# A change to a kernel

A Trainium2 kernel in raw Bass. Each change is traced through the code before it is run; then its result is given, and at the end why.

## The inputs

From the reference program:

~~~python
D_MODEL = 1024
BATCH = 1
SEQ = 256
DEPTH = 2
CTX_LEN = 256
GRID_W = 64
HEAD_DIM = 64
NA_WIDTH = D_MODEL // 2
NA_HEADS = NA_WIDTH // HEAD_DIM
NA_WIN_ROWS = 8
NA_WIN_COLS = 16
NA_QCB = 16
NA_KCB = 32
RW_WIDTH = D_MODEL // 4
RW_HEADS = RW_WIDTH // HEAD_DIM
RW_DECAY_RANK = 64
RW_A_RANK = 64
RW_GATE_RANK = 128
RW_LORA = RW_DECAY_RANK + RW_A_RANK + RW_GATE_RANK
RW_IN = 3 * RW_WIDTH + 2 * RW_LORA
RW_GN_EPS = 64e-5
CV_WIDTH = D_MODEL // 4
CV_CONV_LEN = 31
MIX_WIDTH = NA_WIDTH + RW_WIDTH + CV_WIDTH
IN_WIDTH = 3 * NA_WIDTH + RW_IN + 2 * CV_WIDTH
D_FF = 2816
N_EXPERTS = 8
TOP_K = 2
D_FF_EXPERT = 3584
MOE_BLOCK = 128
N_DENSE_LAYERS = (DEPTH + 1) // 2
N_MOE_LAYERS = DEPTH // 2
RMS_EPS = 1e-6
LN_EPS = 1e-5
D_MIX = D_MODEL
N_Q_HEADS = 8
N_KV_HEADS = 2
GQA_GROUP = N_Q_HEADS // N_KV_HEADS
ATTN_W = N_Q_HEADS * HEAD_DIM
KV_W = N_KV_HEADS * HEAD_DIM
N_SG_HEADS = 4
SG_W = N_SG_HEADS * HEAD_DIM
SG_CHUNK = 128
N_CONV_GROUPS = 4
CONV_K = 3
Q_BLOCK = 128
def setup_inputs(seed=0):
    out = dict(first_inputs(seed))
    for name, value in second_inputs(seed + 1).items():
        if name != "x":
            out[name + "_2"] = value
    return out
def setup_inputs(seed=0):
    import zlib
    import numpy as np
    out = dict(_drawn_inputs(seed))
    spreads = {}
    factors = {'norm1_g': 4.32,
     'na_rpb': 8.0,
     'rw_w2': 3.552,
     'rw_k_k': 3.847,
     'rw_k_a': 3.358,
     'rw_gn_g': 5.64,
     'rw_gn_b': 5.291,
     'cv_dw_b': 4.106,
     'cv_ln_g': 8.0,
     'cv_ln_b': 6.199,
     'norm1_g_2': 3.796,
     'q_norm_g_2': 86.993,
     'k_norm_g_2': 83.574,
     'sg_norm_g_2': 45.24,
     'norm2_g_2': 19.362,
     'norm2_g': 3.282,
     'sg_b_2': 4.489}
    for name, (base, spread) in spreads.items():
        noise = np.random.default_rng([zlib.crc32(name.encode()), seed]).standard_normal(out[name].shape)
        drawn = base * np.exp(spread * noise) if base else spread * noise
        out[name] = jnp.asarray(drawn.astype(out[name].dtype))
    for name, factor in factors.items():
        out[name] = (out[name] * factor).astype(out[name].dtype)
    return out
~~~

## The kernel

This version passes the check below. Parts that the changes do not touch are left out, as marked.

~~~python
from contextlib import ExitStack
import numpy as np
import concourse.bass as bass
from concourse import mybir
F32 = mybir.dt.float32
F32R = mybir.dt.float32r
ACT = mybir.ActivationFunctionType
ALU = mybir.AluOpType
AX = mybir.AxisListType
P = 128
D = 1024
KT = D // P
CTX, LAT = 256, 256
# ... lines 14 to 25 left out
NCH = T // CH
# ... lines 27 to 34 left out
for _name, _n in [("norm1_g", 8), ("norm2_g", 8), ("mod_b", 48), ("mu_prev", 10), ("mu_next", 10),
                  ("w0", 4), ("a0", 4), ("k_k", 2), ("k_a", 2), ("r_k", 2), ("gn_g", 2), ("gn_b", 2),
# ... lines 37 to 96 left out
    lo, _ = CON["eps"]
    for at, v in ((EPS_RMS, 1e-6), (EPS_LN, 1e-5), (EPS_GN, 64e-5), (EPS_KK, 1e-12)):
# ... lines 99 to 110 left out
    def one(self, name):
        assert self.names[self.i] == name, (self.names[self.i], name)
        self.i += 1
        return self.s.one()
    def at(self, name):
        return self.s.at(self.names.index(name) + 1)
# ... lines 117 to 119 left out
    def one(self, times=1):
        self.m += times
        return 1
    def at(self, k):
        return max(self.n + k, 0) if isinstance(k, int) else k + self.n
def build(nc, parts, xt_in, ct_in, con_in, par1_in, par2_in, lora_in, gate2_in, router_in, bias_in,
# ... lines 126 to 145 left out
    arena = sb("arena", ARENA)
# ... lines 147 to 163 left out
        def __init__(self, at=0, buf=None, size=ARENA):
# ... lines 165 to 202 left out
        for _ in range(count):
# ... lines 204 to 222 left out
    def split_high(act, high, n, m, i=None, times=1):
# ... lines 224 to 229 left out
        act.activation(high[:, m % depth, :], slots[:, n % RING, :], ACT.Copy).then_inc(w_high.h, w_high.one(times))
# ... lines 231 to 240 left out
    class Ahead:
# ... lines 242 to 244 left out
        def split_high(self, act):
            for j in range(self.count):
# ... lines 247 to 250 left out
                act.activation(self.high[:, j, :], slots[:, n % RING, :], ACT.Copy).then_inc(w_high.h, w_high.one())
# ... lines 252 to 264 left out
        def __init__(self, cols, at, buf=None):
# ... lines 266 to 277 left out
        def sum(self, pe, k, before=0):
# ... lines 279 to 282 left out
    class Normed:
# ... lines 284 to 303 left out
        def high(self, act, k):
# ... lines 305 to 310 left out
            else:
                c = slice(*self.cols)
                ins = act.activation(high[:, k, c], hT[:, k, c], ACT.Copy)
# ... lines 314 to 344 left out
    class Modulation:
# ... lines 346 to 379 left out
        def copy(self, act, m):
            act.wait_ge(used.h, self.first + 2 * m + 2)
            act.activation(self.rows[:, m % 2, :], bank(7)[:, 0:UNIT], ACT.Copy)\
                .then_inc(self.copied.h, self.copied.one())
# ... lines 384 to 403 left out
    def modulation(runs, ready, x_loaded, late, normed, next_high):
# ... lines 405 to 418 left out
        def _(act):
# ... lines 420 to 426 left out
            for m in range(mod.n // 2):
                mod.copy(act, m)
# ... lines 429 to 452 left out
    def project(tiles, tokens, which, high, after=None):
# ... lines 454 to 457 left out
        _, x_high, x_low = halves_of[which]
# ... lines 459 to 485 left out
        def _(pe):
# ... lines 487 to 511 left out
            for t in range(len(opening), len(tiles)):
# ... lines 513 to 521 left out
                if after:
                    after(pe, t)
# ... lines 524 to 529 left out
    class Taps:
# ... lines 531 to 533 left out
        def some(self, dve, count):
            tap, acc = S("cv_tap"), self.acc
            for t in range(self.next, min(self.next + count, CV_TAPS)):
                for i in range(2):
                    src = self.glu[:, i, self.lo_seq:2, t:t + CTX]
                    if t >= 1:
                        dve.wait_ge(tap.h, tap.at(2 * (t - 1) + i + 1))
                    wt = Q1(self.l, "cv_w", 2 * t + i)
                    if t == 0:
                        dve.tensor_scalar(acc[i], src, wt, Q1(self.l, "cv_b", i), ALU.mult, ALU.add).then_inc(tap.h, tap.one())
                    else:
                        dve.scalar_tensor_tensor(acc[i], src, wt, acc[i], ALU.mult, ALU.add).then_inc(tap.h, tap.one())
            self.next = min(self.next + count, CV_TAPS)
    def attention(pairs, q, k, v, scale, k_tile, v_col, at, mod):
# ... lines 548 to 607 left out
        def _(dve):
            def tops(i):
# ... lines 610 to 614 left out
                if bias is not None:
                    for h in range(2):
                        near = score_bank(i, h)[:, 0:LAT]
                        dve.tensor_tensor(near, near, bias[h], ALU.add).then_inc(b_ok.h, b_ok.one())
# ... lines 619 to 643 left out
        def _(act):
# ... lines 645 to 653 left out
            def copy_turned(i):
                g, j, nt = i // 2, i % 2, len(pairs[i][3])
                if g >= 1 and not j:
                    act.wait_ge(o_ok.h, o_ok.at(g))
                for h in range(2):
                    act.wait_ge(t_ok.h, t_ok.at(2 * i + h + 1))
                    act.activation(ptr[h][:, 0:nt, j * P:(j + 1) * P], v3(bank(4 + h)[:, 0:nt * P], nt), ACT.Copy)\
                        .then_inc(c_ok.h, c_ok.one())
            for i in range(N + 2):
# ... lines 663 to 666 left out
                if i and i <= N and i % 4 == 0:
                    mod.copy(act, i // 4 - 1)
        end_phase()
    def out_project(cols, next_high_buf, n_parts=4):
# ... lines 671 to 674 left out
        def after(pe, t):
            if t == 3:
                pe.wait_ge(added.h, added.at(2))
            if t >= 3:
                stat.sum(pe, t - 3)
            if t == len(tiles) - 1:
                for k in range(t - 2, KT):
                    stat.sum(pe, k)
        tile_done, free, next_high, next_low = project(tiles, Halved(), "mix",
                                                       Arena(12288).take_split(3 * PART, 3), after)
# ... lines 685 to 714 left out
    def feed_forward(kind, n_units, c0, residual, tokens, behind=None, stat=None, next_high=None, taps=None, last=False):
# ... lines 716 to 722 left out
        _, x_high, x_low = halves_of["h"]
# ... lines 724 to 820 left out
        def _(act):
# ... lines 822 to 824 left out
            def body(U, i, times):
                act.wait_ge(used.h, per(i, 6, gate_of(U)))
                act.wait_ge(ac.h, ac.at(per(i, 2, U + 1)))
                if kind == "conv":
                    for h in range(2):
# ... lines 830 to 833 left out
                        for j in range(2):
                            bk = (gate_bank(U), up_bank(U))[h]
                            act.activation(cen[:, U % 2, (2 * h + j) * 256:(2 * h + j + 1) * 256],
                                                  bk[:, j * 256:(j + 1) * 256], ACT.Copy,
                                                  scale=taps(1, 22 * h + 2 * U + j)).then_inc(ce.h, ce.one())
# ... lines 839 to 847 left out
                act.activation(hid_high[:, U % 2, :], hid[:, U % 2, :], ACT.Copy).then_inc(hh.h, hh.one(times))
# ... lines 849 to 867 left out
        def _(dve):
# ... lines 869 to 876 left out
            def body(U, i, times):
# ... lines 878 to 880 left out
                if kind == "conv":
                    for h in range(2):
                        dve.wait_ge(ce.h, ce.at(4 * U + 2 * h + 2))
                        bk = (gate_bank(U), up_bank(U))[h]
                        for side in range(2):
                            if side:
                                dve.wait_ge(tq.h, tq.at(8 * U + 4 * h + 2))
                            for j in range(2):
# ... lines 889 to 891 left out
                                dve.scalar_tensor_tensor(o, q, taps(2 * side, 22 * h + 2 * U + j), o,
# ... lines 893 to 919 left out
    def wide_feed_forward(normed, residual, stat, next_high):
# ... lines 921 to 932 left out
        _, x_high, x_low = halves_of["h"]
# ... lines 934 to 1004 left out
        def _(act):
# ... lines 1006 to 1008 left out
            def halve(e):
# ... lines 1010 to 1012 left out
                act.activation(h_high[half_at(e)], hid[e % n_hid], ACT.Copy).then_inc(hh.h, hh.one())
# ... lines 1014 to 1087 left out
    def recurrence(l, us, at, taps, mod, mod_done, mod_here):
# ... lines 1089 to 1091 left out
        acc, cv_n = taps.acc, (2 - taps.lo_seq) * CTX
# ... lines 1093 to 1122 left out
        an = ["tanh0", "tanh1", "sgd0", "sgd1"]
        for d in range(2):
            an += [f"{x}{hp}{d}" for x in ("sw", "a") for hp in range(2)]
        an += ["ka00", "ka10", "root"] + [f"{x}{d}" for d in range(2) for x in ("ep", "pc", "en")]
        an += ["ka01", "ka11", "g0", "g1"]
        vn = ["kk0", "kk1", "sq", "tw0", "tw1", "kkc"] + [f"scan{x}" for x in pairs] + ["shift", "first", "inv"]
        for d in range(2):
            vn += [f"kd{d}", f"rk0{d}", f"rk1{d}"] + ["kkn0", "kkn1"] * (not d)
            vn += [f"{x}{hp}{d}" for x in ("z", "e", "r") for hp in range(2)] + [f"b1{d}", f"k{d}", f"b{d}"]
        pn = ["kksum", "w0", "w1", "g0", "g1", "kkinv"]
        A_, V_, P_ = Steps(S("rw_act"), an), Steps(S("rw_dve"), vn), Steps(S("rw_pe"), pn)
# ... lines 1134 to 1174 left out
        def _(act):
# ... lines 1176 to 1179 left out
            for d in range(2):
                act.wait_ge(P_.h, P_.at(f"w{d}"))
                for hp in range(2):
                    act.activation(ep[d][:, hp, :], W(d, hp), ACT.Sigmoid, bias=Q1(l, "w0", 2 * d + hp))\
# ... lines 1184 to 1204 left out
            mod.copy(act, mod_done)
            decays(0)
            decays(1)
            for m in (1, 2):
                mod.copy(act, mod_done + m)
            act.wait_ge(V_.h, V_.at("k0"))
            key_scale(1)
            mod.copy(act, mod_done + 3)
            for d in range(2):
                act.wait_ge(P_.h, P_.at(f"g{d}"))
                act.activation(gg[:, 2 * d:2 * d + 2, c0:T], v3(banks[:, 1024 * (1 - d):1024 * (2 - d)], 2)[:, :, 0:n], ACT.Copy)\
                    .then_inc(A_.h, A_.one(f"g{d}"))
            for m in range(4, mod_here):
                mod.copy(act, mod_done + m)
# ... lines 1219 to 1284 left out
                columns(d)
        end_phase()
        gb = Arena(tmp_at)
        lo = v3(us[:, 6:10, :].rearrange("p a b -> p (a b)"), 4)
        take = lambda: gb.take(512, 8)
        DT, DD, LL, D2, D2T, BS, KS, VS, GG_ = (take() for _ in range(9))
        E = [take() for _ in range(2)]
        MB = [take() for _ in range(2)]
        KM = [gb.take(1024).rearrange("p (i w t) -> p i w t", i=8, w=2) for _ in range(2)]
        X = gb.take(512, 2)
        conv = Arena(tmp_at)
        cv_sq, cv_root, cv_inv = conv.take(2 * cv_n, 2), conv.take(4), conv.take(4)
        bnP, bnV = Steps(S("bonus_pe"), ["s0", "s1", "s2"]), Steps(S("bonus_dve"), [f"v{hp}{d}" for d in range(2) for hp in range(2)] +
                                                                  [f"g{hp}{d}" for d in range(2) for hp in range(2)] + ["add"])
        assert gb.at <= GLU_AT
        D4, N1, D4T, D8 = DT, DT, DD, D2T
        lo8 = [v3(lo[:, i, :], 8) for i in range(4)]
        NTb, N2, INT_ = lo8[0], lo8[1], lo8[2]
        RH, UU = v3(lo[:, 3, 0:256], 4), v3(lo[:, 3, 256:512], 4)
        b8 = lambda i: v3(bank(i), 8)
        by_dir = lambda i, j: banks[:, 512 * i:512 * j].rearrange("p (d x) -> p d x", d=2)
        near = lambda of, region: by_dir(of, of + 2)[:, :, region * P:(region + 1) * P]
        RHS_U, BLOCKS, STATE, OUT = range(4)
        dirs = lambda x: x.rearrange("p (j d hp) t -> p d j (hp t)", j=2, d=2)
        step4 = lambda x: x.rearrange("p (d hp) t -> p d (hp t)", d=2)
        y_at = lambda s, j: 3 if j == 0 and s < NG - 1 else 5
        eye = C("eye64").rearrange("p (o t) -> p o t", o=1).broadcast_to((P, 8, CH))
        Y = us
        NG = NCH // 2
        seen = lambda g: l < DEPTH - 1 or g >= NG // 2
        pn, vn, an = [], ["x0"], []
        def tags_of(names, order, g):
            for x in order:
                if x[-1] in "01" and x[:-1] in ("rhs", "old", "w", "u", "dx", "xa", "xb", "y", "yx", "ya", "yb"):
                    if g and (x[0] != "y" or seen(g - 1)):
                        names.append(f"{x}_{g - 1}")
                elif g < NG and (x not in ("mb0", "mb1") or seen(g)):
                    names.append(f"{x}_{g}")
# ... lines 1323 to 1335 stand in the diff
        places = ("p1", "p2", "p3", "p4", "p5", "p6", "p7", "p8")[:4 * len(rest)]
        assert len(places) == 4 * len(rest)
        def fill_pe(pe, g, name):
            if g == 0 and name in places:
                mod.half(pe)
            if g == 1 and name == "p1":
                mod.last(pe)
        def fill_act(act, g, name):
            if g == 0 and name in places[3::4]:
                mod.copy(act, rest[places.index(name) // 4])
        @block.tensor
        def _(pe):
            def products(out, left, right):
                for i in range(8):
                    for h in hs:
                        mm = pe.matmul(out[h, i, :], left[h, i, :], right[h, i, :], start=True, stop=True)
                return mm
            def time_half(h, q):
                return hs[1 - hs.index(h)] if q >= 2 else h
            def items():
                for hp in range(2):
                    for d in range(2):
                        yield hp, d, 2 * d + hp
            def against_zr(keys, g, j):
                rows = 2 if seen(g) else 1
                for hp, d, q in items():
                    c, at = CHUNKS[d][2 * g + j], (2 * j + hp) * P
                    z_r = zr[:, q, c, 0:rows, :].rearrange("p w t -> p (w t)")
                    for h in hs:
                        mm = pe.matmul(bank(3 + d)[time_half(h, q), at:at + rows * CH], keys[h, q, c * CH:(c + 1) * CH], z_r[h],
                                       start=True, stop=True)
                return mm
            def turned(bank_of, at, of, g):
                for j in range(2):
                    for hp, d, q in items():
                        c, o = CHUNKS[d][2 * g + j], at + (2 * j + hp) * CH
                        for h in hs:
                            mm = pe.matmul(bank(bank_of[d])[time_half(h, q), o:o + CH], of(h, q, slice(c * CH, (c + 1) * CH)),
# ... lines 1374 to 1378 left out
            def rhs(s, j):
                old = v3(X[:, j, :], 4)
                if j or s:
                    pe.wait_ge(V_.h, V_.at(f"xb{1 - j}_{s if j else s - 1}"))
                else:
                    pe.wait_ge(V_.h, V_.at("x0"))
                before = (s, 0) if j else (s - 1, 1)
                if before[0] >= 0 and seen(before[0]) and y_at(*before) == 5:
                    pe.wait_ge(A_.h, A_.at(f"yb{before[1]}_{before[0]}"))
                pe.wait_ge(V_.h, V_.at(f"km1_{s}"))
                pe.wait_ge(A_.h, A_.at(f"vs_{s}"))
                def from_old(hp, d, q, start):
                    for h in hs:
                        mm = pe.matmul(bank(5 + d)[time_half(h, q), spot(d, RHS_U, hp)], zr[h, q, CHUNKS[d][2 * s + j], 0, :],
                                       old[h, q, :], start=start, stop=False)
                    return mm
                def from_values(hp, d, q):
                    for h in hs:
                        mm = pe.matmul(bank(5 + d)[h, spot(d, RHS_U, hp)], KM[s % 2][h, 4 * j + q, 0, :], VS[h, 4 * j + q, :],
                                       start=False, stop=hp == 1)
                    return mm
                for hp, d, q in items():
                    mm = from_old(hp, d, q, hp == 0)
                mm.then_inc(P_.h, P_.one(f"old{j}_{s}"))
                for hp in range(2):
                    from_values(hp, 0, hp)
                pe.wait_ge(P_.h, P_.at(f"old{j}_{s}"))
                for hp in range(2):
                    mm = from_values(hp, 1, 2 + hp)
                mm.then_inc(P_.h, P_.one(f"rhs{j}_{s}"))
            def apply(name, region, left, s, j):
                for hp, d, q in items():
                    for h in hs:
                        mm = pe.matmul(bank(5 + d)[h, spot(d, region, hp)], left[h, 4 * j + q, :], RH[h, q, :], start=True, stop=True)
                mm.then_inc(P_.h, P_.one(f"{name}{j}_{s}"))
            def solve_blocks(s, j):
                pe.wait_ge(V_.h, V_.at(f"e4_{s}"))
                pe.wait_ge(A_.h, A_.at(f"rhs{j}_{s}"))
                apply("w", BLOCKS, E[s % 2], s, j)
            def solve(s, j):
                pe.wait_ge(V_.h, V_.at(f"g_{s}"))
# ... lines 1420 to 1426 stand in the diff
                        for h in hs:
                            t = time_half(h, q)
                            mm = pe.matmul(bank(5 + d)[h, spot(d, STATE, hp)], left[t, i, :], right[t, q if first else i, :],
                                           start=first and hp == 0, stop=not first and hp == 1)
                mm.then_inc(P_.h, P_.one(f"dx{j}_{s}"))
            def outputs(s, j):
                if not seen(s):
                    return
                old, b = v3(X[:, j, :], 4), y_at(s, j)
                pe.wait_ge(V_.h, V_.at(f"xa{j}_{s}"))
                for hp, d, q in items():
                    for h in hs:
                        mm = pe.matmul(bank(b + d)[h, spot(d, OUT, hp)], old[h, q, :], zr[h, q, CHUNKS[d][2 * s + j], 1, :],
                                       start=hp == 0, stop=False)
                mm.then_inc(P_.h, P_.one(f"yx{j}_{s}"))
                def from_time(d, q, hp, left, right, last):
                    for h in hs:
                        t = time_half(h, q)
                        mm = pe.matmul(bank(b + d)[h, spot(d, OUT, hp)], left[t], right[t], start=False, stop=last)
                    return mm
                pe.wait_ge(P_.h, P_.at(f"yx{j}_{s}"))
                for hp, d, q in items():
                    from_time(d, q, hp, UU[:, q, :], MB[s % 2][:, 4 * j + q, :], False)
                for hp, d, q in items():
                    mm = from_time(d, q, hp, VS[:, 4 * j + q, :], KM[s % 2][:, 4 * j + q, 1, :], hp == 1)
                mm.then_inc(P_.h, P_.one(f"y{j}_{s}"))
            for g in range(NG):
                s = g - 1
                if g:
                    pe.wait_ge(A_.h, A_.at(f"bs_{s}"))
                for j in range(2):
                    for hp, d, q in items():
                        c, o = CHUNKS[d][2 * g + j], (2 * j + hp) * CH
                        for h in hs:
                            mm = pe.matmul(bank(d)[time_half(h, q), o:o + CH], zr[h, q, c, 0, :], bt[h, q, c * CH:(c + 1) * CH],
                                           start=True, stop=True)
                mm.then_inc(P_.h, P_.one(f"dl_{g}"))
                if g:
                    pe.wait_ge(V_.h, V_.at(f"g_{s}"))
                    pe.wait_ge(A_.h, A_.at(f"vs_{s}"))
                against_zr(bt, g, 0)
                against_zr(bt, g, 1).then_inc(P_.h, P_.one(f"zb_{g}"))
                if g:
                    rhs(s, 0)
                fill_pe(pe, g, "zb")
                pe.wait_ge(V_.h, V_.at(f"dt1_{g}"))
                products(b8(2), DD, DT)
                pe.wait_ge(V_.h, V_.at(f"l_{g}"))
                products(b8(1), DT, DD).then_inc(P_.h, P_.one(f"p1_{g}"))
                if g:
                    solve_blocks(s, 0)
                pe.wait_ge(V_.h, V_.at(f"mb1_{g}" if seen(g) else f"e1_{g}"))
                against_zr(kt, g, 0).then_inc(P_.h, P_.one(f"kb0_{g}"))
                fill_pe(pe, g, "p1")
                pe.wait_ge(V_.h, V_.at(f"d2_{g}"))
                pe.wait_ge(A_.h, A_.at(f"d2t_{g}"))
                products(b8(0), D2T, D2)
                products(b8(1), D2, D2T)
                products(b8(2), D2, E[g % 2]).then_inc(P_.h, P_.one(f"p2_{g}"))
                if g:
                    solve(s, 0)
# ... lines 1488 to 1496 stand in the diff
                fill_pe(pe, g, "p3")
                pe.wait_ge(V_.h, V_.at(f"e3_{g}"))
                pe.wait_ge(A_.h, A_.at(f"d8_{g}"))
                products(b8(2), D8, E[g % 2]).then_inc(P_.h, P_.one(f"p4_{g}"))
                if g:
                    pe.wait_ge(V_.h, V_.at(f"km1_{g}"))
                    outputs(s, 0)
                    rhs(s, 1)
                fill_pe(pe, g, "p4")
                pe.wait_ge(V_.h, V_.at(f"e4_{g}"))
                products(b8(0), LL, E[g % 2])
                products(b8(1), E[g % 2], LL).then_inc(P_.h, P_.one(f"p5_{g}"))
                if g:
                    solve_blocks(s, 1)
                fill_pe(pe, g, "p5")
                pe.wait_ge(V_.h, V_.at(f"nt_{g}"))
                pe.wait_ge(V_.h, V_.at(f"km1_{g}"))
                pe.wait_ge(A_.h, A_.at(f"n_{g}"))
                if g and seen(s):
                    pe.wait_ge(A_.h, A_.at(f"yb0_{s}"))
                products(b8(3), NTb, N1).then_inc(P_.h, P_.one(f"p6_{g}"))
# ... lines 1518 to 1524 stand in the diff
                fill_pe(pe, g, "p7")
                turned((0, 1), 0, lambda h, q, cs: bt[h, q, cs], g).then_inc(P_.h, P_.one(f"bs_{g}"))
                turned((2, 3), 0, lambda h, q, cs: kt[h, q, cs], g).then_inc(P_.h, P_.one(f"ks_{g}"))
                if g:
                    outputs(s, 1)
                pe.wait_ge(V_.h, V_.at(f"g_{g}"))
                pe.wait_ge(A_.h, A_.at(f"ks_{g}"))
                turned((3, 4), 256, lambda h, q, cs: us[h, 4 + q % 2, cs], g).then_inc(P_.h, P_.one(f"vs_{g}"))
                fill_pe(pe, g, "p8")
            for j in range(2):
                rhs(NG - 1, j)
                if not j:
                    pe.wait_ge(S("cv_tap").h, S("cv_tap").at(2 * CV_TAPS))
                    for i in range(2):
                        mm = pe.matmul(bank(3)[:, 0:cv_n], C("mean_cv"), flat(acc[i]), start=i == 0, stop=i == 1)
                    mm.then_inc(cvP.h, cvP.one("mean"))
                fill_pe(pe, NG, f"rhs{j}")
                solve_blocks(NG - 1, j)
                solve(NG - 1, j)
                if not j:
                    for hp in range(2):
                        mm = pe.matmul(bank(hp)[:, 0:n], C("head_sum"), bonus[0][:, hp, c0:T], start=True, stop=True)
                    mm.then_inc(bnP.h, bnP.one("s0"))
                    pe.matmul(bank(2)[:, 0:n], C("head_sum"), bonus[1][:, 0, c0:T], start=True, stop=True)\
                        .then_inc(bnP.h, bnP.one("s1"))
                fill_pe(pe, NG, f"u{j}")
                state(NG - 1, j)
                if not j:
                    pe.wait_ge(cvA.h, cvA.at("sq1"))
                    for b in range(cv_n // P):
                        for i in range(2):
                            mm = pe.matmul(bank(4)[:, b:b + 1], cv_sq[:, i, b * P:(b + 1) * P], C("mean_cv")[:, 0:1],
                                           start=i == 0, stop=i == 1)
                    mm.then_inc(cvP.h, cvP.one("var"))
                else:
                    pe.wait_ge(cvV.h, cvV.at("inv"))
                    for b in range(cv_n // P):
                        mm = pe.matmul(bank(3)[:, b * P:(b + 1) * P], cv_inv[:, b:b + 1].broadcast_to((P, P)), C("ident"),
                                       start=True, stop=True)
                    mm.then_inc(cvP.h, cvP.one("inv"))
                fill_pe(pe, NG, f"dx{j}")
                outputs(NG - 1, j)
                if not j:
                    pe.wait_ge(bnV.h, bnV.at("v00"))
                    pe.matmul(bank(0)[:, 0:n], C("head_sum"), bonus[1][:, 1, c0:T], start=True, stop=True)\
                        .then_inc(bnP.h, bnP.one("s2"))
                fill_pe(pe, NG, f"y{j}")
        @block.scalar
        def _(act):
            def out(name, of, g, b, o):
                act.wait_ge(P_.h, P_.at(f"{of}_{g}"))
                act.activation(o, b8(b), ACT.Copy).then_inc(A_.h, A_.one(f"{name}_{g}"))
            def rhs_out(s, j):
                act.wait_ge(P_.h, P_.at(f"rhs{j}_{s}"))
                act.activation(step4(RH), near(5, RHS_U), ACT.Copy).then_inc(A_.h, A_.one(f"rhs{j}_{s}"))
# ... lines 1580 to 1585 stand in the diff
                act.wait_ge(P_.h, P_.at(f"y{j}_{s}"))
                for d in range(2):
                    c = CHUNKS[d][2 * s + j]
                    act.activation(Y[:, 2 * d:2 * d + 2, c * CH:(c + 1) * CH], v3(near(y_at(s, j), OUT)[:, d, :], 2),
                                   ACT.Copy).then_inc(A_.h, A_.one(f"y{'ab'[d]}{j}_{s}"))
            def turned_out(name, g, first, at, o):
                act.wait_ge(P_.h, P_.at(f"{name}_{g}"))
                src = by_dir(first, first + 2)[:, :, at:at + 256].rearrange("p d (j x) -> p d j x", j=2)
                act.activation(dirs(o), src, ACT.Copy).then_inc(A_.h, A_.one(f"{name}_{g}"))
            for g in range(NG):
                s = g - 1
                if g:
                    rhs_out(s, 0)
                fill_act(act, g, "zb")
                out("d2t", "p1", g, 2, D2T)
                if g:
# ... lines 1602 to 1607 stand in the diff
                if g:
                    y_out(s, 0)
                    rhs_out(s, 1)
                fill_act(act, g, "p4")
                out("n", "p5", g, 1, N1)
# ... lines 1613 to 1618 stand in the diff
                turned_out("ks", g, 2, 0, KS)
                if g:
                    y_out(s, 1)
                turned_out("vs", g, 3, 256, VS)
                fill_act(act, g, "p8")
# ... lines 1624 to 1629 stand in the diff
                        .then_inc(cvA.h, cvA.one("root"))
                fill_act(act, NG, f"rhs{j}")
                fill_act(act, NG, f"u{j}")
                if not j:
                    for i in range(2):
                        act.wait_ge(cvV.h, cvV.at(f"d{i}"))
                        act.activation(cv_sq[:, i, :], flat(acc[i]), ACT.Square).then_inc(cvA.h, cvA.one(f"sq{i}"))
                fill_act(act, NG, f"dx{j}")
                y_out(NG - 1, j)
                fill_act(act, NG, f"y{j}")
            for i in range(2):
                act.wait_ge(cvV.h, cvV.at(f"g{i}"))
                act.activation(flat(acc[i]), flat(acc[i]), ACT.Silu).then_inc(cvA.h, cvA.one(f"o{i}"))
        @block.vector
        def _(dve):
            dve.memset(X[:, :, :], 0.0).then_inc(V_.h, V_.one("x0"))
            mzr = C("mask_zr").rearrange("p (q w t) -> p q w t", q=4, w=2)
            mdt = v3(C("mask_dt"), 4)
            zr_of = lambda d: bank(3 + d).rearrange("p (j hp w t) -> p j hp w t", j=2, hp=2, w=2)
            of_dir = lambda x, d: x.rearrange("p (j d hp) t -> p d j hp t", j=2, d=2)[:, d]
            of_step = lambda x, j, rows: x.rearrange("p (j d hp) w t -> p j d hp (w t)", j=2, d=2)[:, j, :, :, 0:rows * CH]
            per_dir = lambda x, d: x[:, 2 * d:2 * d + 2, :].rearrange("p (o hp) t -> p o hp t", o=1).broadcast_to((P, 2, 2, CH))
            wide = lambda name: C(name).rearrange("p (d o x) -> p d o x", d=2, o=1).broadcast_to((P, 2, 2, P))
            grams = by_dir(0, 2)[:, :, 0:256].rearrange("p d (j x) -> p d j x", j=2)
            def keys_out(g, j, rows):
                src = by_dir(3, 5).rearrange("p d (j hp x) -> p j d hp x", j=2, hp=2)[:, j, :, :, 0:rows * CH]
                mask = mzr.rearrange("p (d hp) w t -> p d hp (w t)", d=2)[:, :, :, 0:rows * CH]
                mult(of_step(KM[g % 2], j, rows), src, mask, f"km{j}_{g}")
            def mult(o, a, b, name):
                dve.tensor_tensor(o, a, b, ALU.mult).then_inc(V_.h, V_.one(name))
            def add(o, a, b, name):
                dve.tensor_tensor(o, a, b, ALU.add).then_inc(V_.h, V_.one(name))
            def copy(o, a, name):
                dve.tensor_copy(o, a).then_inc(V_.h, V_.one(name))
            def after(name):
# ... lines 1665 to 1673 stand in the diff
                own()
                add(step4(new), near(5, STATE), step4(old), f"xa{j}_{s}")
                own()
                for d in range(2):
                    c = CHUNKS[d][2 * s + j]
                    o = new[:, 2 * d:2 * d + 2, :]
                    ins = dve.tensor_tensor(o, o, pc[:, 2 * d:2 * d + 2, c:c + 1].broadcast_to((P, 2, CH)), ALU.mult)
                    if d:
                        ins.then_inc(V_.h, V_.one(f"xb{j}_{s}"))
            for g in range(NG):
                s, rows, e = g - 1, 2 if seen(g) else 1, E[g % 2]
                after(f"dl_{g}")
                mult(dirs(DD), grams, wide("mask_d"), f"d_{g}")
                after(f"zb_{g}")
                for d in range(2):
                    mult(of_dir(DT, d), zr_of(d)[:, :, :, 0, :], per_dir(mdt, d), f"dt{d}_{g}")
                mult(dirs(LL), grams, wide("mask_l"), f"l_{g}")
                own()
                add(e, DT, eye, f"e1_{g}")
# ... lines 1693 to 1699 stand in the diff
                keys_out(g, 0, rows)
                taps.some(dve, 1)
# ... lines 1702 to 1709 stand in the diff
                after(f"p3_{g}")
                own()
                add(e, b8(1), e, f"e3_{g}")
                if g:
                    state(s, 0)
                taps.some(dve, 1)
                after(f"p4_{g}")
                own()
                add(e, b8(2), e, f"e4_{g}")
                taps.some(dve, 1)
# ... lines 1720 to 1730 stand in the diff
                if g:
                    state(s, 1)
                taps.some(dve, 2)
                if g == 1:
                    mod.store(dve)
            assert taps.next == CV_TAPS
            for j in range(2):
                if not j:
                    dve.wait_ge(cvP.h, cvP.at("mean"))
# ... lines 1740 to 1746 stand in the diff
                state(NG - 1, j)
                for hp in range(2):
                    dve.wait_ge(bnP.h, bnP.at("s0" if not j else f"s{1 + hp}"))
                    sums = bank(hp if not j else 2 * (1 - hp))[:, 0:n]
                    dve.tensor_tensor(bonus[j][:, hp, c0:T], sums, v[:, hp, c0:T], ALU.mult).then_inc(bnV.h, bnV.one(f"v{hp}{j}"))
            dve.wait_ge(cvP.h, cvP.at("inv"))
            for i in range(2):
                dve.tensor_tensor(flat(acc[i]), flat(acc[i]), bank(3)[:, 0:cv_n], ALU.mult).then_inc(cvV.h, cvV.one(f"n{i}"))
            for i in range(2):
                dve.wait_ge(cvV.h, cvV.at(f"n{i}"))
                dve.tensor_scalar(flat(acc[i]), flat(acc[i]), Q1(l, "cv_g", i), Q1(l, "cv_beta", i), ALU.mult, ALU.add)\
                    .then_inc(cvV.h, cvV.one(f"g{i}"))
            dve.wait_ge(bnV.h, bnV.at("v11"))
            for d in range(2):
                for hp in range(2):
                    o = bonus[d][:, hp, c0:T]
                    dve.tensor_tensor(o, o, gg[:, 2 * d + hp, c0:T], ALU.mult).then_inc(bnV.h, bnV.one(f"g{hp}{d}"))
            dve.wait_ge(bnV.h, bnV.at("g11"))
            dve.tensor_tensor(bon[:, :, c0:T], bon[:, :, c0:T], bonus[1][:, :, c0:T], ALU.add).then_inc(bnV.h, bnV.one("add"))
        end_phase()
        return Y, gg, bon
    def norm_project(l, sums, cols, gate, next_high_buf):
        Y, gg, bon = sums
        lo, hi = cols
        n, nb, n_parts = hi - lo, (hi - lo) // P, 4
        high = Arena(12320).take_split(3 * PART, 3)
        fb = Arena(5120)
        dv, sq = fb.take(4 * n, 4), fb.take(4 * n, 4)
        small = Arena(4096)
        gn_root, gn_inv = small.take(4 * 8, 4), small.take(4 * 8, 4)
        head_cols = C("head_sum").rearrange("p (h f) -> p h f", h=2)[:, :, 0]
        over_head = lambda a: a.broadcast_to((P, DH))
        hs = [slice(0, DH), slice(DH, 2 * DH)]
        _, x_high, x_low = halves_of["mix"]
        order, rows = (0, 2, 1, 3), (0, 1, 2, 3, 6, 7, 4, 5)
        first = stream["got"]
        ready, added, stat = S("tile_ready"), S("x_residual"), Squares(cols, 0)
        ahead = Ahead(next_high_buf, n_parts, n_parts) if next_high_buf is not None else None
        P_ = Steps(S("gn_pe"), [f"m{q}" for q in order] + ["v0", "v2", "e0", "v1", "e2", "v3", "e1", "e3"])
        A_ = Steps(S("gn_act"), ["s0", "s2", "r0", "s1", "r2", "s3", "r1", "r3"])
        V_ = Steps(S("gn_dve"), ["d0", "d2", "d1", "d3", "i0", "i2", "g0", "b0", "add0", "i1", "g2", "b2", "o0",
# ... lines 1788 to 1862 left out
        def _(act):
            def row_high(k):
                if k in (4, 5):
                    act.wait_ge(V_.h, V_.at(f"o{k - 4}"))
                act.activation(x_high[:, k, lo:hi], mixT[:, k, lo:hi], ACT.Copy).then_inc(t_high.h, t_high.one())
# ... lines 1868 to 1977 left out
    def experts(l, normed):
# ... lines 1979 to 1981 left out
        at = a.at
# ... lines 1983 to 1991 left out
        V_ = Steps(S("route_dve"), ["lg"] + [f"{x}0" for x in ("m", "v", "w", "x", "o")] + ["l2"] +
                   [f"{x}1" for x in ("m", "v", "w", "x", "o")] + ["dif", "sel", "one", "inv", "g2", "s0", "s1", "s2",
                                                                 "key0", "key1", "cnt0", "cnt1", "passes", "tok0", "tok1"])
        A_ = Steps(S("route_act"), ["t0", "e", "t1"])
        P_ = Steps(S("route_pe"), ["lg", "t0", "t1", "pos"])
# ... lines 1997 to 2019 left out
        def _(act):
# ... lines 2021 to 2026 left out
            act.activation(tok_high[:, 0, :], banks[:, 2 * 512:4 * 512], ACT.Copy).then_inc(A_.h, A_.one("t0"))
# ... lines 2028 to 2030 left out
            act.activation(tok_high[:, 1, :], banks[:, 4 * 512:6 * 512], ACT.Copy).then_inc(A_.h, A_.one("t1"))
# ... lines 2032 to 2059 left out
            dve.tensor_scalar(st[6], st[3], 1.0, None, ALU.add).then_inc(V_.h, V_.one("one"))
# ... lines 2061 to 2277 left out
        def _(act):
            with act.Fori(0, passes_of(act)) as p:
                def split(m, i):
                    if m < 3 * N:
# ... lines 2282 to 2284 left out
                        act.activation(high[:, m % 3, :], slots[:, m % RING, :], ACT.Copy).then_inc(wh_ok.h, 1)
                def gathered_out(j, r, first_bank):
                    act.wait_ge(gathered.h, 2 * j + r + 1)
                    act.activation(xg_high[j % 2][:, r * 4:r * 4 + 4, :].rearrange("p k s -> p (k s)"),
                                   banks[:, first_bank * 512:(first_bank + 2) * 512], ACT.Copy).then_inc(xh_ok.h, 1)
                def sent_out(e):
                    act.wait_ge(turned.h, e + 1)
                    act.activation(slot_gate[e % 2], turn_bank(0)[:, LAT:LAT + 1], ACT.Copy)
                    act.activation(sent[e % 2], turn_bank(0)[:, 0:LAT], ACT.Copy).then_inc(tcop.h, 1)
# ... lines 2294 to 2299 left out
                def body(U, i, times):
# ... lines 2301 to 2310 left out
                    act.activation(hid_high[:, U % 2, :], turn_bank(U)[:, 0:256], ACT.Copy).then_inc(hh.h, 1)
# ... lines 2312 to 2389 left out
    def mixer_inputs(l, tokens):
# ... lines 2391 to 2397 left out
        at = a.at
# ... lines 2399 to 2410 left out
        def _(act):
            act.dma_start(bias, bias_in[l, :, :].rearrange("p (q k) -> p q k", k=LAT)).then_inc(b_in.h, 16)
            for t in range(len(tiles)):
                bk = bank(t % 8)
                act.wait_ge(*tile_done(t))
                if t < 4:
                    act.activation(q[:, t, first:T], bk[:, 0:T - first], ACT.Copy, scale=DH ** -0.5).then_inc(free["act"].h, free["act"].one())
                elif t < 8:
                    act.activation(k[:, t - 4, :], bk, ACT.Copy).then_inc(free["act"].h, free["act"].one())
                elif t < 16:
                    p, tok = divmod(t - 8, 4)
                    act.activation(v[:, tok, p * UNIT:(p + 1) * UNIT], bk[:, 0:UNIT], ACT.Copy).then_inc(free["act"].h, free["act"].one())
                elif t < 26:
                    act.activation(us[:, t - 16, :], bk, ACT.Copy, scale=scal[l][:, 32 + t - 16:33 + t - 16]).then_inc(own_part.h, own_part.one())
# ... lines 2425 to 2469 left out
        taps = Taps(l, glu, 0 if ctx_out else 1)
        mod = Modulation([(0, 16, 48), (1, 0, 16)] if l == 0 else [(1, 16, 48)])
        attention(pairs, q, k, v, 1.0, lambda tile: tile, lambda tile, half: tile * P + half * DH, at, mod)
        return recurrence(l, us, 10 * T, taps, mod, len(pairs) // 4, 6 if l == 0 else 5)
    second_high = Arena(12288).take_split(3 * PART, 3)
    def second_mixers(l, tokens, close):
# ... lines 2476 to 2490 left out
        _, x_high, x_low = halves_of["h"]
# ... lines 2492 to 2499 left out
        normal, swapped, turning, g_mean, g_root, g_inv, g_norm, g_turned, g_copied, g_mixed, g_out, taps, c_out = (
            S(f"m2_{x}") for x in ("normal", "swapped", "rotation", "g_mean", "g_root", "g_inv", "g_norm", "g_turned", "g_copied",
                                   "g_mixed", "g_out", "taps", "c_out"))
# ... lines 2503 to 2510 left out
        _, row_highs, row_lows = halves_of["mix"]
# ... lines 2512 to 2649 left out
        def _(act):
# ... lines 2651 to 2655 left out
            def tile_out(t):
# ... lines 2657 to 2668 left out
                act.activation(o, b[:, P if t in (5, 6) else 0:LAT], ACT.Copy).then_inc(copied.h, copied.one())
# ... lines 2670 to 2679 left out
            def copy_turned(i):
# ... lines 2681 to 2684 left out
                act.activation(ptr[:, :, :, j * P:(j + 1) * P], bank(4).rearrange("p (h t k) -> p h t k", h=2, t=2), ACT.Copy)\
                    .then_inc(c_ok.h, c_ok.one())
            def row_high(*rows):
                for k in rows:
                    done, i = (w_ok, k) if k < 4 else (g_out, k - 4) if k < 6 else (c_out, k - 6)
                    act.wait_ge(done.h, done.at(i + 1))
                    act.activation(row_highs[:, k, 0:CTX], mixT[:, k, 0:CTX], ACT.Copy).then_inc(r_high.h, r_high.one())
# ... lines 2692 to 2701 left out
            for i in range(N + 2):
                if i < N:
                    exp(i)
                if i == 0:
                    act.wait_ge(g_turned.h, g_turned.at(1))
                    act.activation(vnt.rearrange("p c n -> p (c n)"), bank(5), ACT.Copy).then_inc(g_copied.h, g_copied.one())
# ... lines 2708 to 2713 left out
                if i == 7:
                    act.wait_ge(loaded[next_part % RING].h, 16 * (next_part // RING + 1))
                    act.wait_ge(used.h, first + 7)
                    act.activation(high[:, 0, :], slots[:, next_part % RING, :], ACT.Copy).then_inc(w_high.h, w_high.one())
# ... lines 2718 to 2721 left out
        def _(dve):
# ... lines 2723 to 2794 left out
            for i in range(N + 5):
# ... lines 2796 to 2819 left out
                if 8 <= i <= 10:
# ... lines 2821 to 2823 left out
                    if tap:
                        dve.wait_ge(taps.h, taps.at(2 * tap))
                    for j in range(2):
# ... lines 2827 to 2829 left out
                        ins.then_inc(taps.h, taps.one())
                if i == 11:
                    dve.wait_ge(taps.h, taps.at(6))
# ... lines 2833 to 2942 left out
    for l in range(DEPTH):
# ... lines 2944 to 2949 left out
        feed_forward("conv", FF_UNITS, CTX, gated(False, 1), normed, stat=stat, next_high=second_high if stat else None,
                     taps=lambda tap, t, l=l: Q2(l, "ffn_w", 44 * tap + t), last=stat is None)
# ... lines 2952 to 2982 left out
def kernel(**i):
# ... lines 2984 to 3021 left out
    near = (c_at >= 0) & (c_at <= 30)
    for l in range(DEPTH):
        vec = dict(norm1_g="norm1_g", norm2_g="norm2_g", mod_b="mod_b", mu_prev="rw_mu_prev", mu_next="rw_mu_next",
                   w0="rw_w0", a0="rw_a0", k_k="rw_k_k", k_a="rw_k_a", r_k="rw_r_k", gn_g="rw_gn_g", gn_b="rw_gn_b",
# ... lines 3026 to 3033 left out
        b = np.where(near, b, np.float32(0))
# ... lines 3035 to 3051 left out
~~~

## The check

Each version is built for the chip and then run in the instruction-level simulator with its race detector on. The run must end, and the outputs must be finite and agree with the reference within bounds. A version can fail by a data race, a semaphore race, a deadlock, NaN or inf, wrong values, a read of memory that it has not written, or a refusal by the build. The simulator fills memory that was never written with NaN and refuses most reads of bytes that still belong to an earlier tile.

## Change 1, to the kernel above

~~~diff
--- before.py
+++ after.py
@@ -1323,13 +1323,13 @@
         for g in range(NG):
             tags_of(pn, ("dl", "zb", "old0", "rhs0", "p1", "w0", "kb0", "p2", "u0", "kb1", "p3", "dx0", "p4", "yx0", "y0", "old1",
                          "rhs1", "p5", "w1", "p6", "u1", "p7", "dx1", "bs", "ks", "yx1", "y1", "vs"), g)
-            tags_of(vn, ("d", "dt0", "dt1", "l", "e1", "mb0", "mb1", "d2", "km0", "d4", "e2", "u0", "km1", "e3", "xa0", "xb0",
-                         "e4", "nt", "int", "n2", "u1", "g", "xa1", "xb1"), g)
-            tags_of(an, ("rhs0", "d2t", "w0", "d4t", "d8", "ya0", "yb0", "rhs1", "n", "w1", "bs", "ks", "ya1", "yb1", "vs"), g)
+            tags_of(vn, ("d", "dt0", "dt1", "l", "e1", "mb0", "mb1", "d2", "km0", "d4", "e2", "km1", "e3", "xa0", "xb0",
+                         "e4", "nt", "int", "g", "xa1", "xb1"), g)
+            tags_of(an, ("rhs0", "d2t", "w0", "d4t", "u0", "d8", "ya0", "yb0", "rhs1", "n", "w1", "n2", "u1", "bs", "ks", "ya1", "yb1", "vs"), g)
         for j in range(2):
             tags_of(pn, (f"old{j}", f"rhs{j}", f"w{j}", f"u{j}", f"dx{j}", f"yx{j}", f"y{j}"), NG)
-            tags_of(vn, (f"u{j}", f"xa{j}", f"xb{j}"), NG)
-            tags_of(an, (f"rhs{j}", f"w{j}", f"ya{j}", f"yb{j}"), NG)
+            tags_of(vn, (f"xa{j}", f"xb{j}"), NG)
+            tags_of(an, (f"rhs{j}", f"w{j}", f"u{j}", f"ya{j}", f"yb{j}"), NG)
         P_, V_, A_ = Steps(S("rc_pe"), pn), Steps(S("rc_dve"), vn), Steps(S("rc_act"), an)
         hs = [slice(0, 64), slice(64, 128)]
         rest = list(range(mod_done + mod_here, mod.n // 2))
@@ -1420,7 +1420,7 @@
                 pe.wait_ge(A_.h, A_.at(f"w{j}_{s}"))
                 apply("u", RHS_U, GG_, s, j)
             def state(s, j):
-                pe.wait_ge(V_.h, V_.at(f"u{j}_{s}"))
+                pe.wait_ge(A_.h, A_.at(f"u{j}_{s}"))
                 for left, right, first in ((BS, UU, True), (KS, VS, False)):
                     for hp, d, q in items():
                         i = 4 * j + q
@@ -1488,9 +1488,10 @@
                 pe.wait_ge(V_.h, V_.at(f"km0_{g}"))
                 against_zr(kt, g, 1).then_inc(P_.h, P_.one(f"kb1_{g}"))
                 fill_pe(pe, g, "p2")
-                pe.wait_ge(V_.h, V_.at(f"e2_{g}"))
+                pe.wait_ge(V_.h, V_.at(f"d4_{g}"))
                 pe.wait_ge(A_.h, A_.at(f"d4t_{g}"))
                 products(b8(0), D4T, D4)
+                pe.wait_ge(V_.h, V_.at(f"e2_{g}"))
                 products(b8(1), D4, E[g % 2]).then_inc(P_.h, P_.one(f"p3_{g}"))
                 if g:
                     state(s, 0)
@@ -1518,7 +1519,8 @@
                 if g:
                     solve(s, 1)
                 fill_pe(pe, g, "p6")
-                pe.wait_ge(V_.h, V_.at(f"n2_{g}"))
+                pe.wait_ge(A_.h, A_.at(f"n2_{g}"))
+                pe.wait_ge(V_.h, V_.at(f"int_{g}"))
                 products(b8(4), N2, INT_).then_inc(P_.h, P_.one(f"p7_{g}"))
                 if g:
                     state(s, 1)
@@ -1580,6 +1582,9 @@
             def blocks_out(s, j):
                 act.wait_ge(P_.h, P_.at(f"w{j}_{s}"))
                 act.activation(step4(RH), near(5, BLOCKS), ACT.Copy).then_inc(A_.h, A_.one(f"w{j}_{s}"))
+            def solved(s, j):
+                act.wait_ge(P_.h, P_.at(f"u{j}_{s}"))
+                act.activation(step4(UU), near(5, RHS_U), ACT.Copy).then_inc(A_.h, A_.one(f"u{j}_{s}"))
             def y_out(s, j):
                 if not seen(s):
                     return
@@ -1602,6 +1607,8 @@
                     blocks_out(s, 0)
                 fill_act(act, g, "p1")
                 out("d4t", "p2", g, 1, D4T)
+                if g:
+                    solved(s, 0)
                 fill_act(act, g, "p2")
                 out("d8", "p3", g, 0, D8)
                 fill_act(act, g, "p3")
@@ -1613,6 +1620,9 @@
                 if g:
                     blocks_out(s, 1)
                 fill_act(act, g, "p5")
+                out("n2", "p6", g, 3, N2)
+                if g:
+                    solved(s, 1)
                 fill_act(act, g, "p6")
                 fill_act(act, g, "p7")
                 turned_out("bs", g, 0, 0, BS)
@@ -1624,6 +1634,7 @@
             for j in range(2):
                 rhs_out(NG - 1, j)
                 blocks_out(NG - 1, j)
+                solved(NG - 1, j)
                 if j:
                     act.wait_ge(cvP.h, cvP.at("var"))
                     act.activation(cv_root[:, 0:cv_n // P], bank(4)[:, 0:cv_n // P], ACT.Sqrt, bias=eps(EPS_LN))\
@@ -1665,9 +1676,6 @@
                 dve.wait_ge(P_.h, P_.at(name))
             def own():
                 dve.wait_ge(V_.s.h, V_.s.m)
-            def solved(s, j):
-                after(f"u{j}_{s}")
-                copy(step4(UU), near(5, RHS_U), f"u{j}_{s}")
             def state(s, j):
                 old, new = v3(X[:, j, :], 4), v3(X[:, 1 - j, :], 4)
                 after(f"dx{j}_{s}")
@@ -1693,7 +1701,6 @@
                 if seen(g):
                     for d in range(2):
                         mult(of_dir(MB[g % 2], d), zr_of(d)[:, :, :, 1, :], per_dir(mzr[:, :, 1, :], d), f"mb{d}_{g}")
-                taps.some(dve, 1)
                 after(f"p1_{g}")
                 copy(D2, b8(1), f"d2_{g}")
                 after(f"kb0_{g}")
@@ -1702,8 +1709,6 @@
                 after(f"p2_{g}")
                 copy(D4, b8(0), f"d4_{g}")
                 add(e, b8(2), e, f"e2_{g}")
-                if g:
-                    solved(s, 0)
                 after(f"kb1_{g}")
                 keys_out(g, 1, rows)
                 taps.some(dve, 1)
@@ -1720,11 +1725,7 @@
                 after(f"p5_{g}")
                 copy(NTb, b8(0), f"nt_{g}")
                 add(INT_, b8(0), eye, f"int_{g}")
-                after(f"p6_{g}")
-                copy(N2, b8(3), f"n2_{g}")
-                if g:
-                    solved(s, 1)
-                taps.some(dve, 1)
+                taps.some(dve, 2)
                 after(f"p7_{g}")
                 own()
                 add(GG_, b8(4), INT_, f"g_{g}")
@@ -1740,7 +1741,6 @@
                     for i in range(2):
                         dve.tensor_tensor(flat(acc[i]), flat(acc[i]), bank(3)[:, 0:cv_n], ALU.subtract)\
                             .then_inc(cvV.h, cvV.one(f"d{i}"))
-                solved(NG - 1, j)
                 if j:
                     dve.wait_ge(cvA.h, cvA.at("root"))
                     dve.reciprocal(cv_inv[:, 0:cv_n // P], cv_root[:, 0:cv_n // P]).then_inc(cvV.h, cvV.one("inv"))
~~~

### Trace

1. Inventory, in diff order.
   - Tag lists: `u0`, `n2`, `u1` leave `vn` and enter `an`; the tail lists do the same for `u{j}`.
   - PE `state`: the wait for `u{j}` moves from V_ to A_.
   - PE p3: the wait is split, `d4` before the bank 0 products and `e2` before the bank 1 products.
   - PE p7: V `n2` becomes A `n2` plus V `int`.
   - ACT: new `solved` (banks 5/6 region RHS_U to UU), called twice in the loop and once per tail j; new `out("n2", "p6", g, 3, N2)`.
   - DVE: `solved` and the `n2` copy go, with `after(u)` and `after(p6)`; one `taps.some(dve, 1)` goes and another becomes 2.

2. Does each queue still emit tags in list order, as `assert self.names[self.i] == name` demands?
   - ACT for g≥1 emits rhs0, d2t, w0, d4t, u0, d8, ya0, yb0, rhs1, n, w1, n2, u1, bs, ks, ya1, yb1, vs, which is the new `an`.
   - For g=0, `tags_of` drops `u0` and `u1` and the code skips them under `if g`; `n2` ends in 2, so it is kept, and `out("n2", ...)` is unconditional.
   - DVE emits d4, e2, km1, e3, xa0, xb0, e4, nt, int, g, xa1, xb1, equal to `vn`.
   - In the tail, ACT gives rhs, w, u, ya, yb and DVE gives xa, xb. All match.

3. Does `assert taps.next == CV_TAPS` hold? Calls per g before were 1 (after mb), 1 (km0), 1 (km1), 1 (e3), 1 (e4), 1 (n2), 2 = 8. They are now 1+1+1+1+2+2 = 8. With the same number of trips the total is unchanged, and `min` caps it as before. Each tap waits on its predecessor through `tap.at(2 * (t - 1) + i + 1)`, so two in one call are ordered.

4. UU: who orders ACT's write against PE's reads?
   - Read after write: `state` waits A `u{j}_{s}`; `outputs` follows on the same PE queue.
   - Write after read, s,0 to s,1: ACT waits P `u1_s`, which follows `y0_s` in `pn`. The Trainium skill's TensorE page has matmuls complete in program order, so the outputs(s,0) reads are finished.
   - s,1 to s+1,0: P `u0_{s+1}` follows `y1_s`.
   - Last trip, j=0 to j=1: `u1` follows `y0` again.
   - UU is `lo[:, 3, 256:512]` and RH is `0:256`, so they are disjoint. The shape of `step4(UU)` equals that of `step4(RH)`, which ACT already writes from `near(5, ...)`. ACT may read PSUM and write SBUF.

5. Banks 5/6: can something touch them while ACT reads u?
   - After `solve(s, 0)`, PE writes banks 3/4 (kb1), 0 and 1 (p3), then `state` waits A `u0_s` before writing 5/6.
   - After `solve(s, 1)`, PE writes bank 4 (p7), then waits A `u1_s`.
   - In the tail, PE writes banks 0, 1, 2 between solve and state.
   - DVE reads 5/6 only after P `dx`, which PE issues after A `u`. The next write of RHS_U, `rhs`, is later on PE still. No collision remains.

6. Did V `u` carry another ordering into `state`? STATE was last read by DVE at `xa1_{s-1}`; `rhs(s, 0)` waited V `xb1_{s-1}`, later than xa. For j=1, `rhs(s, 1)` waited `xb0_s`. BS and KS come from ACT at trip s, before `u0_s` in the A_ count, so the new wait covers them directly. VS is covered in `rhs`. Nothing was lost.

7. p3 with the weaker wait.
   - `products(b8(0), D4T, D4)` writes bank 0. Its earlier reader is the D4 copy, closed by V `d4`; its operands are closed by `d4` and `d4t`.
   - Meanwhile DVE's e2 reads bank 2 and writes E. The first products use neither.
   - `products(b8(1), D4, E)` then has `e2` for E and `d4t` for bank 1's ACT read.
   - p4 writes bank 2 after V `e3`, later than e2. The order is sound.

8. N2 and p7.
   - ACT reads bank 3 after P `p6_g`. PE in that time writes 5/6, then waits A `n2_g`; the next bank 3 writer, `turned((2, 3), ...)`, comes after p7.
   - DVE's last earlier bank 3 access, km1, was awaited before p6.
   - p7 writes bank 4: km1 and `yb0_s` were both awaited before p6.
   - INT_ is closed by V `int_g`, which also frees bank 0 for `bs`. Bank 1's reader is A `n_g`, awaited before p6.
   - Rewriting N2 at g+1 follows P `p6_{g+1}`, hence after p7_g. For g=0, N2's storage in `lo` belongs to the earlier phase, closed by `end_phase()`.

9. DVE with `after(p6)` gone: the next dependent work is `after(p7)`, `own()`, then `add(GG_, b8(4), INT_)`. p7 is later than p6 in P_, and `own()` covers INT_. GG_'s reader `solve(s, 1)` sits before p7 on PE. At e3, `own()` still covers e2. In the tail, `state` has its own waits on dx.

10. Can the queues circle?
   - Trip g≥1: ACT d4t needs p2; u0 needs `solve(s, 0)`, which needs A `w0` (earlier on ACT) and V `g_s` (previous trip). PE p3 needs d4 and d4t, both ahead; `state` needs A u0. ACT d8 then needs p3.
   - Second half: n needs p5, w1 needs solve_blocks (rhs1 earlier), n2 needs p6 (needs n, nt, km1, yb0, all earlier), u1 needs A w1. p7 needs n2 and int. No back edge.
   - g=0: `fill_act` copies fall at p4 and, in layer 0, at p8; n2 stands between these places and needs only p6. The bodies of `mod.half` and `mod.last` are left out, but the p4 copy still precedes n2 on ACT.
   - Tail j=0: u0, then sq waits on cvV d, which DVE emits before waiting for dx0. Tail j=1: u1 stands before the `var` wait, and var was sent at j=0. DVE waits root, then gives inv, which PE needs only after state. It drains.

11. Values: both moved operations are fp32 copies. ScalarE's Copy is already used on the same kind of data (D4T, N1, RH), so the arithmetic is unchanged within rounding.

12. Weighing: no fault was found. The riskiest new access is ACT's read of banks 5/6 in `solved`; it is closed by `pe.wait_ge(A_.h, A_.at(f"u{j}_{s}"))` in `state`. The split p7 wait is closed by keeping `int`. The forecast is that the version passes.

Verdict before the run: it passes the check (chance of passing: 93 in 100).

### Result

The version passed the check. It also gave the right result on a Trainium2 chip.

## Why change 1 passed

A near version failed with a data race:

~~~text
RaceCondition: Single-core race (core 0)
READ(arena) without proper synchronization with prior op WRITE(arena) which is DVE instruction #267, but this READ is only synchronized with DVE instructions through #266.
Prior Instruction I-4722 : DVE TensorTensor out=[dt.float32@arena_set+4096:[[22680, 128], [1, 512]]] in=[dt.float32@banks_set:[[4096, 128], [1, 512]], dt.float32@constants_set+384:[[4052, 128], [0, 8], [1, 64]]] op=AluOpType.add  update:S[rc_dve]++1
[cut]
~~~

From that version to this one:

~~~diff
--- before.py
+++ after.py
@@ -1521,4 +1521,5 @@
                 fill_pe(pe, g, "p6")
                 pe.wait_ge(A_.h, A_.at(f"n2_{g}"))
+                pe.wait_ge(V_.h, V_.at(f"int_{g}"))
                 products(b8(4), N2, INT_).then_inc(P_.h, P_.one(f"p7_{g}"))
                 if g:
~~~

The weak point is the p7 product, `products(b8(4), N2, INT_)`. In the kernel before the change the vector queue emitted `nt`, `int`, `n2` in that order, so the single wait on V `n2` also covered the write of INT_. The change moves `n2` to the scalar queue through `out("n2", "p6", g, 3, N2)`. Its chain goes back through p6, which waits V `nt` but not `int`, so A `n2` says nothing about `add(INT_, b8(0), eye, f"int_{g}")`.

The added line `pe.wait_ge(V_.h, V_.at(f"int_{g}"))` restores that order. It is the only line by which the near version differs.

The message fits. The prior write is an add of 512 elements of `banks_set` and an 8-by-64 broadcast constant, signalled on `rc_dve`, which is the form of `int`. The reader was synchronized through DVE #266 and the write is #267: one short, as `int` comes right after `nt`. The part of the message shown does not name the reader, but the one differing line is a tensor-queue wait just before p7, and p7 is the only printed tensor product that reads INT_.

The deciding rule comes from the code and the message: a wait on one queue's semaphore covers another queue's write only if that write is in its chain. The same wait also orders `int`'s read of bank 0 before the `bs` products overwrite it; that pair is not run separately.

The trace in hindsight. Step 8 decided it: "INT_ is closed by V `int_g`, which also frees bank 0 for `bs`" names the line that the near version lacks, and step 12 repeats that the p7 wait is closed by keeping `int`. Step 12 ranks the scalar read of banks 5/6 as riskier, while the near run shows that the p7 operand breaks once its wait is left out; the scalar read was not tested that way.

The tap count in step 3 recounts to 8 before and 8 after. Step 8 on N2's storage at g=0 leans on `end_phase()`, and step 10 on `mod.half` and `mod.last`, whose bodies are left out. The pass settles the deadlock doubt for this build, and the chip run gave the right result.

To carry over. When a copy moves to another engine and its consumer's wait moves with it, list every earlier write on the old queue that the old wait covered by queue order, and check that each one the consumer reads is still covered by a wait.
